# A change to a kernel

A Trainium2 kernel in raw Bass. Each change is traced through the code before it is run; then its result is given, and at the end why.

## The inputs

From the reference program:

~~~python
D_MODEL = 1024
BATCH = 1
SEQ = 512
DEPTH = 1
N_META = 16
HEAD_DIM = 64
SB_HEADS = D_MODEL // (2 * HEAD_DIM)
RW_HEADS = D_MODEL // (2 * HEAD_DIM)
SB_WIDTH = SB_HEADS * HEAD_DIM
RW_WIDTH = RW_HEADS * HEAD_DIM
DECAY_LORA = 64
AAA_LORA = 64
GATE_LORA = 128
RW_SHIFT_WIDTH = 3 * RW_WIDTH + DECAY_LORA + AAA_LORA + GATE_LORA
P_IN = 3 * SB_WIDTH + RW_SHIFT_WIDTH + 2 * D_MODEL
D_FF = -(-8 * D_MODEL // (3 * 256)) * 256
Q_BLOCK = 128
RMS_EPS = 1e-6
GN_EPS = 64e-5
kernel_name = 'hybrid_stickbreak_rwkv7_block'
_drawn_inputs = setup_inputs
def setup_inputs(seed: int = 0) -> dict:
    key = jax.random.key(seed)
    ks = jax.random.split(key, 26)
    nrm = lambda k, shape, s: jax.random.normal(k, shape, jnp.float32) * s
    L = DEPTH
    return {
        'x': nrm(ks[0], (BATCH, SEQ, D_MODEL), 1.0),
        'meta_tokens': nrm(ks[1], (N_META, D_MODEL), 1.0),
        'norm_mix_pre': 1.0 + nrm(ks[2], (L, D_MODEL), 0.05),
        'norm_mix_post': 1.0 + nrm(ks[3], (L, D_MODEL), 0.05),
        'w_in': nrm(ks[4], (L, D_MODEL, P_IN), D_MODEL ** -0.5),
        'rw_shift_mu': jax.random.uniform(ks[5], (L, RW_SHIFT_WIDTH), jnp.float32),
        'rw_decay_up': nrm(ks[6], (L, DECAY_LORA, RW_WIDTH), 0.5 * DECAY_LORA ** -0.5),
        'rw_decay_base': jax.random.uniform(ks[7], (L, RW_WIDTH), jnp.float32, -6.0, -1.0),
        'rw_aaa_up': nrm(ks[8], (L, AAA_LORA, RW_WIDTH), AAA_LORA ** -0.5),
        'rw_aaa_base': nrm(ks[9], (L, RW_WIDTH), 0.1),
        'rw_gate_up': nrm(ks[10], (L, GATE_LORA, RW_WIDTH), GATE_LORA ** -0.5),
        'rw_k_k': 0.85 + nrm(ks[11], (L, RW_WIDTH), 0.1),
        'rw_k_a': 1.0 + nrm(ks[12], (L, RW_WIDTH), 0.1),
        'rw_r_k': nrm(ks[13], (L, RW_HEADS, HEAD_DIM), 0.1),
        'rw_ln_gain': 1.0 + nrm(ks[14], (L, RW_WIDTH), 0.05),
        'rw_ln_bias': nrm(ks[15], (L, RW_WIDTH), 0.02),
        'w_branch_sb': nrm(ks[16], (L, SB_WIDTH, D_MODEL), SB_WIDTH ** -0.5),
        'w_branch_rw': nrm(ks[17], (L, RW_WIDTH, D_MODEL), RW_WIDTH ** -0.5),
        'w_out': nrm(ks[18], (L, D_MODEL, D_MODEL), D_MODEL ** -0.5),
        'norm_ffn_pre': 1.0 + nrm(ks[19], (L, D_MODEL), 0.05),
        'norm_ffn_post': 1.0 + nrm(ks[20], (L, D_MODEL), 0.05),
        'w_ffn_gate': nrm(ks[21], (L, D_MODEL, D_FF), D_MODEL ** -0.5),
        'w_ffn_up': nrm(ks[22], (L, D_MODEL, D_FF), D_MODEL ** -0.5),
        'w_ffn_down': nrm(ks[23], (L, D_FF, D_MODEL), D_FF ** -0.5),
    }
def setup_inputs(seed=0):
    import zlib
    import numpy as np
    out = dict(_drawn_inputs(seed))
    spreads = {}
    factors = {'rw_decay_up': 5.002, 'rw_aaa_base': 2.815, 'rw_ln_bias': 5.548}
    for name, (base, spread) in spreads.items():
        noise = np.random.default_rng([zlib.crc32(name.encode()), seed]).standard_normal(out[name].shape)
        drawn = base * np.exp(spread * noise) if base else spread * noise
        out[name] = __import__('jax').numpy.asarray(drawn.astype(out[name].dtype))
    for name, factor in factors.items():
        out[name] = (out[name] * factor).astype(out[name].dtype)
    return out
~~~

## The kernel

This version passes the check below. Parts that the changes do not touch are left out, as marked.

~~~python
from contextlib import ExitStack
import concourse.bass as bass
from concourse import mybir
F32 = mybir.dt.float32
F32R = mybir.dt.float32r
U8 = mybir.dt.uint8
ALU = mybir.AluOpType
ACT = mybir.ActivationFunctionType
P = 128
D = 1024
SEQ = 512
META = 16
T = META + SEQ
HALF = T // 2
KT = D // P
HD = 64
PAIRS = 4
C = 64
PAD = C - META
NC_ = 1 + SEQ // C
TP = NC_ * C
LEVELS = 6
DFF = 2816
FT = DFF // P
QB = SEQ // P
RMS_EPS = 1e-6
GN_EPS = 64e-5
DEC = 0.6065306597126334
BIG_Z = 40.0
N_ZERO = 3
HIDDEN = -1e30
SQ, SK, SV, RR, RK, RV, XWA, XG, GSB, GRW = 0, 4, 8, 12, 16, 20, 24, 25, 26, 34
V_MU, V_DB, V_AB, V_KK, V_KA, V_RK, V_LG, V_LB = 0, 14, 18, 22, 26, 30, 34, 38
NVEC = 42
K_ID, K_TRI, K_CTRI, K_BLK, K_LT, K_LE, K_IST, K_RST = 0, 128, 256, 384, 512, 576, 640, 704
NK = K_RST + T
NB = LEVELS * C
RAW = 4
SPL = 2
BLOCKS = (4, 0, 1, 2, 3)
ORDER = [("xwa", XWA, 0), ("xg", XG, 0)]
# ... lines 42 to 44 left out
N_IN = len(ORDER)
AHEAD = 3
MERGE = []
# ... lines 48 to 52 left out
U_MIX = N_IN
U_OUT = U_MIX + 3 * KT
U_FFN = U_OUT + KT
U_DOWN = U_FFN + 2 * FT
N_UNITS = U_DOWN + FT
N_FFN_LOOP = 2 * FT // RAW
assert U_FFN % SPL == 0 and 2 * FT % RAW == 0 and RAW % SPL == 0
PREP_PE = ["decay", "aaa", "norm"]
PREP_ACT = ["sig", "ksq", "aaa", "inc", "inv", "exc", "rnorm"]
PREP_DVE = ["csum", "max", "recip", "kkn", "a", "bneg", "b", "k_a", "kmod", "rk"]
PREP_POOL = ["csum_x", "kk", "chunk", "r", "k"]
INV_ITEMS = {"A": (["A"], [], ["aab", "xt0", "arb"], ["ixt"]),
# ... lines 65 to 67 left out
SEQ_ITEMS = {"B": ([], [], [], ["bh"]),
# ... lines 69 to 71 left out
             "Z": (["Z"], ["z"], [], []),
             "SA": (["SA"], ["sa"], ["decay"], []),
             "S": (["OUT", "S"], ["out"], ["s"], [])}
ATT_ITEMS = {**{f"Q{_j}": ([f"Q{_j}"], [f"z{_j}"], [], [f"m{_j}"] if _j < 4 else []) for _j in range(5)},
             "M": ([], [], ["min1", "min0"], []),
             "E1": ([], ["exp1"], [], []), "E0": ([], ["exp0"], [], []),
             "L1": ([], ["ln1"], ["max1"], []), "L0": ([], ["ln0"], ["max0"], []),
             "H1": ([], [], ["hi1", "lo1"], []), "H0": ([], [], ["hi0", "lo0"], []),
             **{f"C{_j}": ([f"C{_j}"], [], [f"s{_j}"], []) for _j in range(5)},
             "V1": ([], ["w1"], [], []), "V0": ([], ["w0", "wm"], [], []),
             "O": (["O"], ["o"], [], [])}
ITEMS = {"inv": INV_ITEMS, "seq": SEQ_ITEMS, "att": ATT_ITEMS}
POST_ITEMS = {"mean": (["mean0", "mean1"], ["sq0", "sq1"], ["centre0", "centre1"], []),
              "var": (["var0", "var1"], ["root0", "root1"], ["recip0", "recip1"], []),
              "gate": (["gate0", "gate1"], ["gain0", "gain1"], ["norm0", "norm1"], ["bonus0", "bonus1"]),
              "out": ([], ["hi0", "hi1"], ["out0", "out1"], ["lo0", "lo1"])}
LATE = [("osb", 0), ("mean", 0), ("unit", 0), ("unit", 1), ("var", 0), ("mean", 1), ("unit", 2), ("gate", 0),
        ("out", 0), ("unit", 3), ("var", 1), ("unit", 4), ("gate", 1), ("out", 1), ("unit", 5)]
LATE += [("unit", i) for i in range(2 * AHEAD, len(MERGE))]
POST_PE, POST_ACT, POST_DVE, POST_POOL = (
    [("post", r, step) for item, r in LATE if item in POST_ITEMS for step in POST_ITEMS[item][e]] for e in range(4))
OUT_ORDER = (3, 0, 1, 2)
DOWN_ORDER = (2, 3, 0, 1)
HELD = 6
U_HELD = N_UNITS - HELD
def tail_steps(lists):
    return [f"{s}{t - i}" for t in range(QB + len(lists) - 1) for i, steps in enumerate(lists)
            if 0 <= t - i < QB for s in steps]
TAIL_1_ACT = ["sq0", "root0", "sq1", "root1", "sq_f0", "root_f0", "sq_f1", "root_f1",
              "sq2", "root2", "sq_f2", "root_f2", "sq3", "root3", "sq_f3", "root_f3"]
TAIL_1 = ["rec0", "z0", "res0", "rec1", "z1", "res1", "rec_f0", "xn0", "rec_f1", "xn1",
          "rec2", "z2", "res2", "rec_f2", "xn2", "rec3", "z3", "res3", "rec_f3", "xn3"]
TAIL_FFN = ["silu", "act", "hi", "lo"]
TAIL_2_ACT = tail_steps([["sq_a", "sq_b", "root"]])
TAIL_2 = tail_steps([["gain_a", "mean_a", "gain_b", "rec", "res_a", "res_b"]])
FFN_AT = len(TAIL_1)
LAST_AT = FFN_AT + FT * len(TAIL_FFN)
def after(steps, n, step):
    return n * len(steps) + steps.index(step) + 1
def mixing_order():
    heads = 2 * PAIRS
    att = [("att", 0, f"Q{j}") for j in range(5)]
    for h in range(heads):
# ... lines 115 to 142 left out
MIXING = mixing_order()
LAST_C = NC_ - 1
LEFT_OUT = [("seq", LAST_C, s) for s in ("T0", "T1", "S", "bh", "kh", "decay", "s")]
MIX_PE, MIX_ACT, MIX_DVE, MIX_POOL = (
    [(kind, n, step) for kind, n, item in MIXING for step in ITEMS[kind][item][e] if (kind, n, step) not in LEFT_OUT]
    for e in range(4))
def upto(steps, kind, n, step):
    return steps.index((kind, n, step)) + 1
def build(nc, x, meta, w_in, w_sb, w_rw, w_out, w_g, w_u, w_d, decay_up, aaa_up, gate_up,
          vecs, g_mix_pre, g_mix_post, g_ffn_pre, g_ffn_post, kf, kb, out):
    with ExitStack() as ctx:
        def sem(name):
            return ctx.enter_context(nc.semaphore(name))
# ... lines 156 to 158 left out
        def sb(name, shape, dt=F32):
            size = 1
            for n in shape[1:]:
                size *= n
            size *= 1 if dt == U8 else 4
            t = nc.alloc_sbuf_tensor_at(name, shape, dt, offset=cursor[0])
            cursor[0] += (size + 31) // 32 * 32
            assert cursor[0] <= end, (name, cursor[0], end)
            return t
# ... lines 168 to 183 left out
        h_hi = sb("h_hi", [P, KT, T], F32R)
        h_lo = sb("h_lo", [P, KT, T], F32R)
# ... lines 186 to 234 left out
        def st(name):
            return sb(name, [P, PAIRS, C])
# ... lines 237 to 243 left out
        NS = 1280 + SEQ
# ... lines 245 to 252 left out
        mg_hi = sb("merged_hi", [P, KT, SEQ], F32R)
        mg_lo = sb("merged_lo", [P, KT, SEQ], F32R)
# ... lines 255 to 267 left out
        def at(offset, name, shape, dt=F32):
            cursor[0] = offset
            return sb(name, shape, dt)
# ... lines 271 to 274 left out
        ztok = [at(ffn_at + n, f"z_tok{b}", [P, D]) for b, n in enumerate((20480, 53504, 57600, 78080))]
# ... lines 276 to 285 left out
        psum = ctx.enter_context(nc.psum_tensor("psum", [P, 8, 512], F32))
        def bank(b, n=512):
            return psum[:, b, 0:n]
        def both(b):
            return psum[:, b:b + 2, 0:HALF]
        def halves(ap):
            return ap.rearrange("p (a b) -> p a b", a=2)
        def quads(b, n):
            return psum[:, b, 0:PAIRS * n].rearrange("p (q n) -> p q n", q=PAIRS)
# ... lines 295 to 303 left out
        w_split = sem("w_split")
        w_used = sem("w_used")
# ... lines 306 to 310 left out
        n_hi = sem("norm_hi")
        n_lo = sem("norm_lo")
# ... lines 313 to 331 left out
        mrg_dve = sem("merge_dve")
# ... lines 333 to 337 left out
        tail_dve = sem("tail_dve")
        f_sig = sem("ffn_sig")
        stored = sem("stored")
        block = ctx.enter_context(nc.Block())
        def tile_of(w, f):
            return w[:, f * P:(f + 1) * P].rearrange("(k p) n -> p k n", p=P)
        def raw3(u, k=KT):
            return raw[u % RAW][:, 0:k * P].rearrange("p (k n) -> p k n", k=k)
        def load_unit(sp, u):
            if u >= RAW:
                sp.wait_ge(w_split, u - RAW + 1)
            if u < U_MIX:
                sp.dma_start(raw3(u), tile_of(w_in, ORDER[u][1])).then_inc(w_in_raw[u % RAW], 16)
            elif u < U_OUT:
                kind, j = MERGE[u - U_MIX]
                if kind == "branch":
                    half = KT // 2
                    sp.dma_start(raw3(u)[:, 0:half], tile_of(w_sb, j)).then_inc(w_in_raw[u % RAW], 16)
                    sp.dma_start(raw3(u)[:, half:KT], tile_of(w_rw, j)).then_inc(w_in_raw[u % RAW], 16)
                else:
                    f = (GSB if kind == "gate_sb" else GRW) + j
                    sp.dma_start(raw3(u), tile_of(w_in, f)).then_inc(w_in_raw[u % RAW], 16)
            elif u < U_FFN:
                k = u - U_OUT
                sp.dma_start(raw[u % RAW][:], w_out[k * P:(k + 1) * P, :]).then_inc(w_in_raw[u % RAW], 16)
            else:
                k = u - U_DOWN
                sp.dma_start(raw[u % RAW][:], w_d[k * P:(k + 1) * P, :]).then_inc(w_in_raw[u % RAW], 16)
        def split(u):
            if U_OUT + SPL <= u < U_FFN:
                return o_hi[u - U_OUT - SPL], o_lo[u - U_OUT - SPL]
            if U_HELD <= u < N_UNITS - SPL:
                return held_hi[u - U_HELD], held_lo[u - U_HELD]
            return w_hi[u % SPL], w_lo[u % SPL]
        def landed(u):
            n = sum(1 + (U_MIX <= v < U_OUT and MERGE[v - U_MIX][0] == "branch")
                    for v in range(u % RAW, u + 1, RAW))
            return 16 * n
        def hi_unit(act, u):
            act.wait_ge(w_in_raw[u % RAW], landed(u))
            if SPL <= u < U_OUT + SPL or U_FFN + SPL <= u < U_HELD:
                act.wait_ge(w_used, u - SPL + 1)
            elif U_FFN <= u < U_FFN + SPL:
                act.wait_ge(w_used, u - KT + 1)
            elif u >= N_UNITS - SPL:
                act.wait_ge(w_used, u - HELD + 1)
            nc.scalar.activation(split(u)[0][:], raw[u % RAW][:], ACT.Copy).then_inc(w_hi_done, 1)
        def lo_unit(dve, u):
            dve.wait_ge(w_hi_done, u + 1)
            hi, lo = split(u)
            nc.vector.tensor_sub(lo[:], raw[u % RAW][:], hi[:].bitcast(F32)).then_inc(w_split, 1)
        def products(u, w0, outs, xh, xl, kts, last=False):
            hi, lo = w_hi[u % SPL], w_lo[u % SPL]
            n = 0
            total = 3 * len(kts)
            for i, k in enumerate(kts):
                for w, xs in ((hi, xh), (hi, xl), (lo, xh)):
                    for o, (c0, c1) in outs:
                        mm = nc.tensor.matmul(o, w[:, (w0 + i) * P:(w0 + i + 1) * P], xs[:, k, c0:c1],
                                              start=(n == 0), stop=(n == total - 1))
                    n += 1
            return mm
        WIDTH = [SEQ - P * j for j in range(QB)] + [SEQ]
        OFF = [sum(WIDTH[:j]) for j in range(QB + 1)]
        KEYS = [(META + P * j, P) for j in range(QB)] + [(0, META)]
        PART = (slice(0, NS // 2), slice(NS // 2, NS))
        I0, I1 = (0, 2), (1, 3)
        S0, S1 = 4, 5
        CBANK, QBANK = 6, 7
        def cols(c):
            return slice(c * C, (c + 1) * C)
        def head(h):
            return slice(h * C, (h + 1) * C)
        def y_of(p):
            return ar[:, 0, p, C:TP]
        @block.sync
        def _(sp):
            sp.dma_start(xb[4][0:META, :], meta).then_inc(x_in[4], 16)
            sp.dma_start(xb[0][:], x[0:P, :]).then_inc(x_in[0], 16)
            sp.dma_start(g_row[:], g_mix_pre.to_broadcast([P, D])).then_inc(gain_in, 16)
            sp.dma_start(ident, kf[:, K_ID:K_ID + P]).then_inc(ident_in, 16)
            for b in range(1, QB):
                sp.dma_start(xb[b][:], x[b * P:(b + 1) * P, :]).then_inc(x_in[b], 16)
            load_unit(sp, 0)
            sp.dma_start(vrow[:], vecs).then_inc(vec_in, 16)
            load_unit(sp, 1)
            for dst, src in ((masks_f[:], kb), (consts[:, K_TRI:NK], kf[:, K_TRI:NK]), (lora[0:64, :], decay_up),
                             (lora[64:P, :], aaa_up), (gup[:], gate_up)):
                sp.dma_start(dst, src).then_inc(const_in, 16)
            for u in range(2, U_FFN):
                load_unit(sp, u)
                if u == U_FFN - 3:
                    sp.wait_ge(w_used, U_OUT)
                    sp.wait_ge(mrg_dve, 4 * KT)
                    for i, g in enumerate((g_mix_post, g_ffn_pre, g_ffn_post)):
                        sp.dma_start(grows[:, i, :], g.to_broadcast([P, D])).then_inc(rows_in, 16)
                    for b in OUT_ORDER:
                        sp.dma_start(resid[:, b, :], x[b * P:(b + 1) * P, :]).then_inc(resid_in, 16)
            with sp.Fori(0, N_FFN_LOOP) as i:
                for s in range(RAW):
                    sp.wait_ge(w_split, i * RAW + (U_FFN + s - RAW + 1))
                    f = i * (RAW // 2) + s // 2
                    w = (w_g, w_u)[s % 2]
                    sl = (U_FFN + s) % RAW
                    sp.dma_start(raw[sl][:, :].rearrange("p (k n) -> p k n", k=KT),
                                 w.rearrange("(k p) n -> p k n", p=P)[:, :, bass.ds(f * P, P)]
                                 ).then_inc(w_in_raw[sl], 16)
            for u in range(U_DOWN, N_UNITS):
                load_unit(sp, u)
            for n, b in enumerate(DOWN_ORDER):
                for h, part in enumerate("ab"):
                    sp.wait_ge(tail_dve, LAST_AT + TAIL_2.index(f"res_{part}{n}") + 1)
                    sp.dma_start(out[b * P:(b + 1) * P, 512 * h:512 * h + 512],
                                 resid[:, b, 512 * h:512 * h + 512]).then_inc(stored, 16)
            sp.wait_ge(stored, 32 * QB)
        @block.gpsimd
        def _(pool):
            g = nc.gpsimd
            def lo_beside(us):
                for u in us:
                    pool.wait_ge(w_hi_done, u + 1)
                    g.tensor_sub(w_lo[u % SPL][:], raw[u % RAW][:], w_hi[u % SPL][:].bitcast(F32)).then_inc(w_split, 1)
            lo_beside([0])
            pool.wait_ge(const_in, 16 * 5)
# ... lines 462 to 517 left out
            for item, r in LATE:
                for q in range(2):
# ... lines 520 to 524 left out
                    if item == "out":
                        pool.wait_ge(post_act, upto(POST_ACT, "post", r, f"hi{q}"))
                        g.tensor_sub(orw_lo[:, p, :], yo[q][:], orw_hi[:, p, :].bitcast(F32)).then_inc(post_pool, 1)
        def gate_no(i):
            kind, j = MERGE[i]
            return 2 * j + (kind == "gate_rw")
        def norm_cols(b):
            return (0, META) if b == 4 else (META + P * b, P)
        @block.scalar
        def _(act):
            s_ = nc.scalar
            def norm_hi(n, width, c0, b=None):
                b = n % 4 if b is None else b
                for h in range(2):
                    act.wait_ge(n_tp, n + h + 1)
                    s_.activation(h_hi[:, 4 * h:4 * h + 4, c0:c0 + width], quads(b + h, width),
                                  ACT.Copy).then_inc(n_hi, 1)
            def square(i):
                b = BLOCKS[i]
                n = META if b == 4 else P
                act.wait_ge(x_in[b], 16)
                s_.activation(xn[b][0:n, :], xb[b][0:n, :], ACT.Square,
                              accum_out=small[0:n, b:b + 1]).then_inc(n_sq, 1)
            def root(i):
                b = BLOCKS[i]
                act.wait_ge(n_dve, 2 * i + 3)
                s_.activation(small[:, 24 + b:25 + b], small[:, 16 + b:17 + b], ACT.Sqrt).then_inc(n_rs, 1)
# ... lines 552 to 673 left out
            for kind, i in LATE:
# ... lines 675 to 680 left out
                if kind == "mean":
                    for q in range(2):
                        act.wait_ge(post_dve, upto(POST_DVE, "post", i, f"centre{q}"))
                        if i:
                            act.wait_ge(post_pe, upto(POST_PE, "post", i - 1, f"var{q}"))
                        s_.activation(ysq[q][:], y_of(2 * i + q), ACT.Square).then_inc(post_act, 1)
                if kind == "var":
                    for q in range(2):
# ... lines 689 to 703 left out
                if kind == "unit":
                    u = U_MIX + i
                    what, j = MERGE[i]
                    act.wait_ge(w_used, u + 1)
                    if what == "branch":
                        hi_unit(act, u + 2)
                        act.wait_ge(mrg_dve, 4 * j + 3)
                        s_.activation(mg_hi[:, j, :], mrg_t[0][:], ACT.Copy).then_inc(mrg_hi, 1)
                    else:
                        n = gate_no(i)
                        if j >= AHEAD:
                            act.wait_ge(mrg_dve, 4 * (j - AHEAD) + 2)
                        s_.activation(sig_t[n % (2 * AHEAD)][:], bank(n % 2), ACT.Sigmoid).then_inc(gate_out, 1)
                        hi_unit(act, u + 2)
            for k in range(KT - 2):
                hi_unit(act, U_OUT + k + 2)
            def tail_root(block, count):
                act.wait_ge(tail_act, count)
                s_.activation(small[:, 16 + block:17 + block], small[:, block:block + 1], ACT.Sqrt,
                              bias=small[:, 6:7], scale=1.0 / D).then_inc(tail_act, 1)
            def tail_square(block, t, count):
                if t < QB - 1:
                    act.wait_ge(blocks_done, t + 1)
                else:
                    act.wait_ge(w_used, U_FFN)
                s_.activation(ztok[block][:], psum[:, 2 * block:2 * block + 2, :], ACT.Square,
                              accum_out=small[:, block:block + 1]).then_inc(tail_act, 1)
                tail_root(block, count)
            act.wait_ge(eps_ok, 1)
            def out_square(n):
                tail_square(OUT_ORDER[n], n, TAIL_1_ACT.index(f"sq{n}") + 1)
            def ffn_square(n):
                b = OUT_ORDER[n]
                act.wait_ge(tail_dve, TAIL_1.index(f"res{n}") + 1)
                s_.activation(ztok[b][:], resid[:, b, :], ACT.Square,
                              accum_out=small[:, b:b + 1]).then_inc(tail_act, 1)
                tail_root(b, TAIL_1_ACT.index(f"sq_f{n}") + 1)
            def out_hi(n):
                norm_hi(10 + 2 * n, P, P * OUT_ORDER[n], 2 * OUT_ORDER[n])
            out_square(0)
            out_square(1)
            ffn_square(0)
            ffn_square(1)
            out_square(2)
            out_hi(0)
            out_hi(1)
            ffn_square(2)
            hi_unit(act, U_FFN)
            hi_unit(act, U_FFN + 1)
            out_square(3)
            out_hi(2)
            ffn_square(3)
            out_hi(3)
            with act.Fori(0, N_FFN_LOOP) as i:
                for s in range(RAW):
                    u0 = U_FFN + s
                    act.wait_ge(w_used, i * RAW + (u0 + 1))
                    if s % 2 == 0:
                        t = s // 2
                        act.wait_ge(tail_dve, i * (2 * len(TAIL_FFN)) + (FFN_AT + (t - 2) * len(TAIL_FFN) + 1))
                        s_.activation(ffn_t[t][:], bank(2 * t), ACT.Sigmoid).then_inc(f_sig, 1)
                    v = u0 + 2
                    act.wait_ge(w_in_raw[v % RAW], i * 16 + landed(v))
# ... lines 767 to 769 left out
            for t, b in enumerate(DOWN_ORDER):
# ... lines 771 to 774 left out
                act.wait_ge(tail_act, len(TAIL_1_ACT) + TAIL_2_ACT.index(f"sq_b{t}") + 1)
                act.wait_ge(tail_dve, LAST_AT + TAIL_2.index(f"mean_a{t}") + 1)
                s_.activation(small[:, 16 + b:17 + b], small[:, 8 + b:9 + b], ACT.Sqrt,
                              bias=small[:, 12 + b:13 + b], scale=1.0 / D).then_inc(tail_act, 1)
        @block.vector
        def _(dve):
            v_ = nc.vector
            def norm_lo(n, width, c0, b=None):
                b = n % 4 if b is None else b
                for h in range(2):
                    dve.wait_ge(n_hi, n + h + 1)
                    v_.tensor_sub(h_lo[:, 4 * h:4 * h + 4, c0:c0 + width], quads(b + h, width),
                                  h_hi[:, 4 * h:4 * h + 4, c0:c0 + width].bitcast(F32)).then_inc(n_lo, 1)
            def mean(i):
                b = BLOCKS[i]
                dve.wait_ge(n_sq, i + 1)
                v_.tensor_scalar(small[:, 8 + b:9 + b], small[:, b:b + 1], 1.0 / D, RMS_EPS,
                                 ALU.mult, ALU.add).then_inc(n_dve, 1)
                dve.wait_ge(n_dve, 2 * i + 2)
                v_.reciprocal(small[:, 16 + b:17 + b], small[:, 8 + b:9 + b]).then_inc(n_dve, 1)
# ... lines 795 to 809 left out
            norm_lo(8, norm_cols(3)[1], norm_cols(3)[0])
            dve.wait_ge(w_split, 1)
            lo_unit(dve, 1)
            dve.wait_ge(vec_ok, 1)
# ... lines 814 to 818 left out
            for u, (kind, f, p) in enumerate(ORDER):
# ... lines 820 to 841 left out
                if q - 1 in range(PAIRS) and step == 0:
                    dve.wait_ge(bonus_pe, q)
                    m = HALF - META
                    v_.tensor_mul(bonus[:, q - 1, 0:m], psum[:, 6, META:HALF], vv[:, q - 1, C:C + m])
                    v_.tensor_mul(bonus[:, q - 1, m:SEQ], psum[:, 7, 0:HALF], vv[:, q - 1, C + m:TP]).then_inc(bonus_dve, 1)
                if q in range(PAIRS) and step == 1:
                    dve.wait_ge(prep_pe, after(PREP_PE, q, "norm"))
                    v_.tensor_scalar(halves(ksq[:]), both(4), 1e-24, None, ALU.max).then_inc(prep_dve, 1)
                    dve.wait_ge(prep_dve, after(PREP_DVE, q, "max"))
                    v_.reciprocal(rnorm[:], ksq[:]).then_inc(prep_dve, 1)
# ... lines 852 to 872 left out
            def pairs_of(ap):
                return ap.unsqueeze(1).to_broadcast([P, PAIRS, ap.shape[1]])
            for kind, n, s in MIXING:
# ... lines 876 to 916 left out
                if kind == "att" and s[0] == "H":
                    part = PART[int(s[1])]
                    dve.wait_ge(mix_dve, upto(MIX_DVE, "att", h, f"max{s[1]}"))
                    v_.tensor_copy(sp_hi[:, part], sp_[:, part]).then_inc(mix_dve, 1)
                    dve.wait_ge(mix_dve, upto(MIX_DVE, "att", h, f"hi{s[1]}"))
                    v_.tensor_sub(sp_lo[:, part], sp_[:, part], sp_hi[:, part].bitcast(F32)).then_inc(mix_dve, 1)
                if kind == "att" and s[0] == "C":
# ... lines 924 to 929 left out
            for kind, i in LATE:
                if kind == "mean":
                    for q in range(2):
                        dve.wait_ge(post_pe, upto(POST_PE, "post", i, f"mean{q}"))
                        y = y_of(2 * i + q)
                        v_.scalar_tensor_tensor(y, bank(4 + q), -1.0 / HD, y, ALU.mult, ALU.add).then_inc(post_dve, 1)
                if kind == "var":
                    for q in range(2):
# ... lines 938 to 944 left out
                if kind == "out":
                    for q in range(2):
                        dve.wait_ge(post_pool, upto(POST_POOL, "post", i, f"bonus{q}"))
                        dve.wait_ge(post_pe, upto(POST_PE, "post", i, f"gate{q}"))
                        if i:
                            dve.wait_ge(post_pool, upto(POST_POOL, "post", i - 1, f"lo{q}"))
                        v_.tensor_mul(yo[q][:], bank(2 + 2 * i + q), y_of(2 * i + q)).then_inc(post_dve, 1)
                if kind == "unit":
                    u = U_MIX + i
                    what, j = MERGE[i]
                    lo_unit(dve, u + 2)
                    if what == "branch":
                        n = 2 * j
                        dve.wait_ge(w_used, u + 1)
                        dve.wait_ge(gate_out, n + 2)
                        if j:
                            dve.wait_ge(mrg_dve, 4 * j)
                        b = 2 + 2 * (j % 2)
                        v_.tensor_mul(mrg_t[0][:], bank(b), sig_t[n % (2 * AHEAD)][:]).then_inc(mrg_dve, 1)
                        v_.tensor_mul(mrg_t[1][:], bank(b + 1), sig_t[(n + 1) % (2 * AHEAD)][:]).then_inc(mrg_dve, 1)
                        dve.wait_ge(mrg_dve, 4 * j + 2)
                        v_.tensor_add(mrg_t[0][:], mrg_t[0][:], mrg_t[1][:]).then_inc(mrg_dve, 1)
                        dve.wait_ge(mrg_hi, j + 1)
                        v_.tensor_sub(mg_lo[:, j, :], mrg_t[0][:], mg_hi[:, j, :].bitcast(F32)).then_inc(mrg_dve, 1)
            for k in range(KT - 2):
                lo_unit(dve, U_OUT + k + 2)
            def inverse(b, roots):
                dve.wait_ge(tail_act, roots)
                v_.reciprocal(small[:, 24 + b:25 + b], small[:, 16 + b:17 + b]).then_inc(tail_dve, 1)
            def normed(b, row, rec):
                dve.wait_ge(tail_dve, rec)
                v_.scalar_tensor_tensor(ztok[b][:].rearrange("p (a n) -> p a n", a=2), psum[:, 2 * b:2 * b + 2, :],
                                        small[:, 24 + b:25 + b], grows[:, row, :].rearrange("p (a n) -> p a n", a=2),
                                        ALU.mult, ALU.mult).then_inc(tail_dve, 1)
            def add_residual(b, z):
                dve.wait_ge(tail_dve, z)
                v_.tensor_add(resid[:, b, :], resid[:, b, :], ztok[b][:]).then_inc(tail_dve, 1)
            def out_norm(n):
                b = OUT_ORDER[n]
                inverse(b, TAIL_1_ACT.index(f"root{n}") + 1)
                normed(b, 0, TAIL_1.index(f"rec{n}") + 1)
                add_residual(b, TAIL_1.index(f"z{n}") + 1)
            def ffn_norm(n):
                b = OUT_ORDER[n]
                inverse(b, TAIL_1_ACT.index(f"root_f{n}") + 1)
                dve.wait_ge(tail_dve, TAIL_1.index(f"rec_f{n}") + 1)
                v_.scalar_tensor_tensor(ztok[b][:], resid[:, b, :], small[:, 24 + b:25 + b],
                                        grows[:, 1, :], ALU.mult, ALU.mult).then_inc(tail_dve, 1)
            def out_lo(n):
                norm_lo(10 + 2 * n, P, P * OUT_ORDER[n], 2 * OUT_ORDER[n])
            dve.wait_ge(rows_in, 48)
            dve.wait_ge(resid_in, 16 * QB)
            out_norm(0)
            out_norm(1)
            ffn_norm(0)
            ffn_norm(1)
            out_norm(2)
            out_lo(0)
            out_lo(1)
            ffn_norm(2)
            lo_unit(dve, U_FFN)
            lo_unit(dve, U_FFN + 1)
            out_norm(3)
            out_lo(2)
            ffn_norm(3)
            out_lo(3)
            with dve.Fori(0, N_FFN_LOOP) as i:
                per = 2 * len(TAIL_FFN)
                for s in range(RAW):
                    u0 = U_FFN + s
                    v = u0 + 2
                    dve.wait_ge(w_hi_done, i * RAW + (v + 1))
                    v_.tensor_sub(w_lo[v % SPL][:], raw[v % RAW][:], w_hi[v % SPL][:].bitcast(F32)).then_inc(w_split, 1)
                    if s % 2 == 1:
                        t = s // 2
                        at = FFN_AT + t * len(TAIL_FFN)
                        dve.wait_ge(f_sig, i * 2 + (t + 1))
                        v_.tensor_mul(ffn_t[t][:], bank(2 * t), ffn_t[t][:]).then_inc(tail_dve, 1)
                        dve.wait_ge(tail_dve, i * per + (at + 1))
                        v_.tensor_mul(ffn_u[t][:], bank(2 * t + 1), ffn_t[t][:]).then_inc(tail_dve, 1)
                        dve.wait_ge(tail_dve, i * per + (at + 2))
                        tile = i * 2 + t
                        v_.tensor_scalar(act_hi[:, bass.ds(tile, 1), :], ffn_u[t][:].unsqueeze(1), 1.0, None,
                                         ALU.mult).then_inc(tail_dve, 1)
                        dve.wait_ge(tail_dve, i * per + (at + 3))
                        v_.tensor_tensor(act_lo[:, bass.ds(tile, 1), :], ffn_u[t][:].unsqueeze(1),
                                         act_hi[:, bass.ds(tile, 1), :].bitcast(F32),
                                         ALU.subtract).then_inc(tail_dve, 1)
            for k in range(2, FT):
                lo_unit(dve, U_DOWN + k)
            for t, b in enumerate(DOWN_ORDER):
                for h, part in enumerate("ab"):
                    c = slice(512 * h, 512 * h + 512)
                    dve.wait_ge(tail_act, len(TAIL_1_ACT) + TAIL_2_ACT.index(f"sq_{part}{t}") + 1)
                    v_.tensor_mul(ztok2[b][:, c], psum[:, 2 * b + h, :], grows[:, 2, c]).then_inc(tail_dve, 1)
                    if h == 0:
                        v_.tensor_scalar(small[:, 12 + b:13 + b], small[:, b:b + 1], 1.0 / D, RMS_EPS,
                                         ALU.mult, ALU.add).then_inc(tail_dve, 1)
                inverse(b, len(TAIL_1_ACT) + TAIL_2_ACT.index(f"root{t}") + 1)
                dve.wait_ge(tail_dve, LAST_AT + TAIL_2.index(f"rec{t}") + 1)
                for h in range(2):
                    c = slice(512 * h, 512 * h + 512)
                    v_.scalar_tensor_tensor(resid[:, b, c], ztok2[b][:, c], small[:, 24 + b:25 + b], resid[:, b, c],
                                            ALU.mult, ALU.add).then_inc(tail_dve, 1)
        @block.tensor
        def _(pe):
            t_ = nc.tensor
            def norm_transpose(n, src, width, b=None):
                for h in range(2):
                    if b is None and n >= 4:
                        pe.wait_ge(n_lo, n + h - 3)
                    for k in range(4):
                        f = (4 * h + k) * P
                        mm = t_.transpose(quads((n % 4 if b is None else b) + h, width)[:, k, :], src[0:width, f:f + P],
                                          ident[0:width, 0:width])
                    mm.then_inc(n_tp, 1)
            pe.wait_ge(ident_in, 16)
            for i, b in enumerate(BLOCKS):
                pe.wait_ge(n_x, i + 1)
                norm_transpose(2 * i, xn[b][:, :], META if b == 4 else P)
            pe.wait_ge(vec_in, 16)
            t_.transpose(psum[:, 7, 0:NVEC], vrow[:], ident[0:NVEC, 0:NVEC]).then_inc(vec_tp, 1)
            pe.wait_ge(n_lo, 10)
            pe.wait_ge(vec_ok, 1)
            for u, (kind, f, p) in enumerate(ORDER):
                pe.wait_ge(w_split, u + 1)
                if u >= 2:
                    pe.wait_ge(in_out, u - 1)
# ... lines 1073 to 1075 left out
                else:
                    outs = [(bank(b, HALF), (0, HALF)), (bank(b + 1, HALF), (HALF, T))]
                products(u, 0, outs, h_hi, h_lo, range(KT)).then_inc(w_used, 1)
                q, step = divmod(u - 5, 4)
                hv = ((0, HALF), (HALF, T))
                if u == 2:
                    pe.wait_ge(const_in, 16 * 5)
                if q in range(PAIRS) and step == 0:
# ... lines 1084 to 1086 left out
                    for i, (c0, c1) in enumerate(hv):
                        mm = t_.matmul(bank(4 + i, HALF), lora[0:64, q * P:q * P + P], twx[0:64, c0:c1], start=True, stop=True)
                    mm.then_inc(prep_pe, 1)
                if q - 1 in range(PAIRS) and step == 0:
                    pe.wait_ge(prep_dve, after(PREP_DVE, q - 1, "rk"))
                    for i, (c0, c1) in enumerate(hv):
                        mm = t_.matmul(bank(6 + i, HALF), blk, rkp[:, c0:c1], start=True, stop=True)
                    mm.then_inc(bonus_pe, 1)
                if q in range(PAIRS) and step == 1:
                    if q:
# ... lines 1097 to 1121 left out
            def heads(outs, terms):
                for p in range(PAIRS):
                    for i, (w, m) in enumerate(terms):
                        for hd in (head(0), head(1)):
                            mm = t_.matmul(outs[hd, p, :], w(hd, p), m(hd, p), start=(i == 0), stop=(i == len(terms) - 1))
                return mm
            def whole(t):
                return lambda hd, p: t[hd, p, :]
            def identity(hd, p):
                return st_id[hd, :]
            LAST = LEVELS - 1
            pe.wait_ge(tri_ok, 1)
            for kind, n, s in MIXING:
# ... lines 1135 to 1174 left out
                if kind == "seq" and s == "Z":
# ... lines 1176 to 1178 left out
                    a_c = lambda hd, p: ar[hd, 0, p, cols(c)]
                    heads(quads(S0, C), [(a_c, whole(s_st)), (whole(aak), whole(v_tm))][0 if c else 1:]).then_inc(mix_pe, 1)
                if kind == "seq" and s == "SA":
                    pe.wait_ge(mix_act, upto(MIX_ACT, "seq", c, "z"))
                    pe.wait_ge(mix_dve, upto(MIX_DVE, "inv", c, f"xt{LAST}"))
                    heads(quads(S1, C), [(whole(xt[c % 3]), whole(z_st))]).then_inc(mix_pe, 1)
                    if c == LAST_C:
                        products(U_MIX, 0, [(bank(0), (META, T))], h_hi, h_lo, range(KT)).then_inc(w_used, 1)
                if kind == "seq" and s == "S":
                    pe.wait_ge(mix_act, upto(MIX_ACT, "seq", c, "sa"))
                    r_c = lambda hd, p: ar[hd, 1, p, cols(c)]
                    heads(quads(S0, C), [(whole(s_st), r_c), (whole(v_tm), whole(ark)),
                                         (whole(sa_st), whole(arb[c % 3]))][0 if c else 1:]).then_inc(mix_pe, 1)
                    if c == LAST_C:
                        continue
                    heads(quads(S1, C), [(whole(bh), whole(sa_st)), (whole(kh), whole(v_tm))]).then_inc(mix_pe, 1)
                if kind == "att":
# ... lines 1196 to 1208 left out
                    if s[0] == "C":
# ... lines 1210 to 1220 left out
                        for part in (sp_hi, sp_lo):
                            mm = t_.matmul(psum[0:kn, CBANK, SEQ - WIDTH[j]:SEQ], tri_r[0:kn, 0:kn],
                                           part[0:kn, OFF[j]:OFF[j] + WIDTH[j]], start=(j == 3 and part is sp_hi),
                                           stop=(j == 4 and part is sp_lo), skip_group_check=True)
                        mm.then_inc(mix_pe, 1)
                    if s == "O":
                        ps = psum[rows, QBANK, :]
# ... lines 1228 to 1231 left out
                        for j in range(QB):
                            mm = t_.matmul(ps[:, SEQ - WIDTH[j]:SEQ], vtok[:, j, vc], z_h[:, OFF[j]:OFF[j] + WIDTH[j]],
                                           start=False, stop=(j == QB - 1))
                        mm.then_inc(mix_pe, 1)
            for kind, i in LATE:
                if kind == "osb":
                    pe.wait_ge(mix_act, len(MIX_ACT))
                    pe.wait_ge(mix_dve, len(MIX_DVE))
                if kind == "mean":
                    for q in range(2):
                        if i:
                            pe.wait_ge(post_dve, upto(POST_DVE, "post", i - 1, f"centre{q}"))
                        t_.matmul(bank(4 + q), blk, y_of(2 * i + q), start=True, stop=True).then_inc(post_pe, 1)
                if kind == "var":
                    for q in range(2):
                        pe.wait_ge(post_act, upto(POST_ACT, "post", i, f"sq{q}"))
                        if i:
                            pe.wait_ge(post_act, upto(POST_ACT, "post", i - 1, f"root{q}"))
                        t_.matmul(bank(6 + q), blk, ysq[q][:], start=True, stop=True).then_inc(post_pe, 1)
                if kind == "gate":
                    for q in range(2):
                        if i:
                            pe.wait_ge(post_dve, upto(POST_DVE, "post", i, f"centre{q}"))
                        f0 = (2 * i + q) * P
                        t_.matmul(bank(2 + 2 * i + q), gup[:, f0:f0 + P], sg[:, META:T], start=True, stop=True).then_inc(post_pe, 1)
                if kind == "unit":
                    u = U_MIX + i
                    what, j = MERGE[i]
                    if i == 0:
                        continue
                    pe.wait_ge(w_split, u + 1)
                    if what == "branch":
                        if j == 0:
                            pe.wait_ge(osb_l, 1)
                        if j >= 2:
                            pe.wait_ge(mrg_dve, 4 * (j - 2) + 2)
                        b = 2 + 2 * (j % 2)
                        products(u, 0, [(bank(b), (0, SEQ))], osb_hi, osb_lo, range(PAIRS))
                        if j == 0:
                            pe.wait_ge(post_dve, len(POST_DVE))
                            pe.wait_ge(post_pool, len(POST_POOL))
                        products(u, PAIRS, [(bank(b + 1), (0, SEQ))], orw_hi, orw_lo, range(PAIRS)).then_inc(w_used, 1)
                    else:
                        n = gate_no(i)
                        if n >= 2:
                            pe.wait_ge(gate_out, n - 1)
                        products(u, 0, [(bank(n % 2), (META, T))], h_hi, h_lo, range(KT)).then_inc(w_used, 1)
            def block_products(u, k, b, hi, lo, hs, n):
                wh, wl = split(u)
                for i, (xs, w) in enumerate(((hi, wh), (hi, wl), (lo, wh))):
                    for h in hs:
                        mm = t_.matmul(bank(2 * b + h), xs[:, k, P * b:P * b + P], w[:, 512 * h:512 * h + 512],
                                       start=(k == 0 and i == 0), stop=(k == n - 1 and i == 2))
                return mm
            def activated(k, b):
                if k == 0 and b == 2:
                    pe.wait_ge(tail_dve, FFN_AT + (FT - 2) * len(TAIL_FFN))
                if k == 0 and b == 0:
                    pe.wait_ge(tail_dve, LAST_AT)
            pe.wait_ge(gate_out, 2 * KT)
            def out_block(k, b):
                return block_products(U_OUT + k, k, b, mg_hi, mg_lo, range(2), KT)
            def out_transpose(n):
                pe.wait_ge(tail_dve, TAIL_1.index(f"xn{n}") + 1)
                norm_transpose(10 + 2 * n, ztok[OUT_ORDER[n]][:, :], P, 2 * OUT_ORDER[n])
            for k in range(KT):
                pe.wait_ge(w_split, U_OUT + k + 1)
                pe.wait_ge(mrg_dve, 4 * (k + 1))
                for b in OUT_ORDER[:2]:
                    mm = out_block(k, b)
                    if k == KT - 1:
                        mm.then_inc(blocks_done, 1)
            for k in range(KT):
                mm = out_block(k, OUT_ORDER[2])
            mm.then_inc(blocks_done, 1)
            out_transpose(0)
            out_transpose(1)
            for k in range(KT):
                out_block(k, OUT_ORDER[3]).then_inc(w_used, 1)
            out_transpose(2)
            out_transpose(3)
            pe.wait_ge(n_lo, 18)
            with pe.Fori(0, N_FFN_LOOP) as i:
                per = 2 * len(TAIL_FFN)
                for s in range(RAW):
                    u = U_FFN + s
                    t = s // 2
                    pe.wait_ge(w_split, i * RAW + (u + 1))
                    step = 1 + s % 2
                    pe.wait_ge(tail_dve, i * per + (FFN_AT + (t - 2) * len(TAIL_FFN) + step))
                    products(u, 0, [(bank(s), (0, SEQ))], h_hi, h_lo, range(KT)).then_inc(w_used, 1)
            early, late = DOWN_ORDER[:2], DOWN_ORDER[2:]
            turns = [(k, b) for bs in (early, late) for k in range(2) for b in bs] + \
                    [(k, b) for k in range(2, FT - HELD) for b in DOWN_ORDER]
            for k, b in turns:
                if b == DOWN_ORDER[0]:
                    pe.wait_ge(w_split, U_DOWN + k + 1)
                activated(k, b)
                mm = block_products(U_DOWN + k, k, b, act_hi, act_lo, range(2), FT)
                if b == DOWN_ORDER[-1]:
                    mm.then_inc(w_used, 1)
            for b in DOWN_ORDER:
                for h in range(2):
                    for k in range(FT - HELD, FT):
                        if b == DOWN_ORDER[0] and h == 0:
                            pe.wait_ge(w_split, U_DOWN + k + 1)
                        mm = block_products(U_DOWN + k, k, b, act_hi, act_lo, (h,), FT)
                    mm.then_inc(blocks_done, 1)
def tables():
    import numpy as np
    i = np.arange(P)
    row, col = i[:, None], i[None, :]
# ... lines 1344 to 1357 left out
def kernel(**inputs):
# ... lines 1359 to 1374 left out
    args = [nc.dram_tensor(f"in_{n}", v.shape, mybir.dt.from_np(v.dtype), kind="ExternalInput").ap()
            for n, v in arrays.items()]
    out = nc.dram_tensor("out", (SEQ, D), F32, kind="ExternalOutput").ap()
# ... lines 1378 to 1381 left out
~~~

## The check

Each version is built for the chip and then run in the instruction-level simulator with its race detector on. The run must end, and the outputs must be finite and agree with the reference within bounds. A version can fail by a data race, a semaphore race, a deadlock, NaN or inf, wrong values, a read of memory that it has not written, or a refusal by the build. The simulator fills memory that was never written with NaN and refuses most reads of bytes that still belong to an earlier tile. The race detector takes semaphore waits and drains, with what follows from them, as order. Queue order serves between TensorE's matmuls and transposes, except in the row-tile case below; on another engine it does not order a compute instruction's write after an earlier compute instruction's read, whatever the distance. It also counts as data races, when nothing orders them, two engines on one PSUM bank and 32-partition quadrant, reads included; two matmuls from different row tiles of one tiling mode into one bank and quadrant; and two Pool instructions in which different Q7 cores both read or both write the same 16 partitions, the cores being counted from each operand's start partition. A wait on an engine's compute instruction covers its earlier compute instructions. Most reads of SBUF or PSUM bytes last written under another tensor's name are refused, padding included.

## Change 1, to the kernel above

~~~diff
--- before.py
+++ after.py
@@ -90,7 +90,9 @@
 LATE += [("unit", i) for i in range(2 * AHEAD, len(MERGE))]
 POST_PE, POST_ACT, POST_DVE, POST_POOL = (
     [("post", r, step) for item, r in LATE if item in POST_ITEMS for step in POST_ITEMS[item][e]] for e in range(4))
-OUT_ORDER = (3, 0, 1, 2)
+OUT_ORDER = (0, 1, 2, 3)
+FIRST = 3 * P
+OUT_BANKS = (6, 0, 2, 4)
 DOWN_ORDER = (2, 3, 0, 1)
 HELD = 6
 U_HELD = N_UNITS - HELD
@@ -426,7 +428,7 @@
                 sp.dma_start(dst, src).then_inc(const_in, 16)
             for u in range(2, U_FFN):
                 load_unit(sp, u)
-                if u == U_FFN - 3:
+                if u == U_FFN - 1:
                     sp.wait_ge(w_used, U_OUT)
                     sp.wait_ge(mrg_dve, 4 * KT)
                     for i, g in enumerate((g_mix_post, g_ffn_pre, g_ffn_post)):
@@ -726,7 +728,7 @@
                     act.wait_ge(blocks_done, t + 1)
                 else:
                     act.wait_ge(w_used, U_FFN)
-                s_.activation(ztok[block][:], psum[:, 2 * block:2 * block + 2, :], ACT.Square,
+                s_.activation(ztok[block][:], psum[:, OUT_BANKS[block]:OUT_BANKS[block] + 2, :], ACT.Square,
                               accum_out=small[:, block:block + 1]).then_inc(tail_act, 1)
                 tail_root(block, count)
             act.wait_ge(eps_ok, 1)
@@ -739,7 +741,7 @@
                               accum_out=small[:, b:b + 1]).then_inc(tail_act, 1)
                 tail_root(b, TAIL_1_ACT.index(f"sq_f{n}") + 1)
             def out_hi(n):
-                norm_hi(10 + 2 * n, P, P * OUT_ORDER[n], 2 * OUT_ORDER[n])
+                norm_hi(10 + 2 * n, P, P * OUT_ORDER[n], OUT_BANKS[OUT_ORDER[n]])
             out_square(0)
             out_square(1)
             ffn_square(0)
@@ -973,7 +975,7 @@
                 v_.reciprocal(small[:, 24 + b:25 + b], small[:, 16 + b:17 + b]).then_inc(tail_dve, 1)
             def normed(b, row, rec):
                 dve.wait_ge(tail_dve, rec)
-                v_.scalar_tensor_tensor(ztok[b][:].rearrange("p (a n) -> p a n", a=2), psum[:, 2 * b:2 * b + 2, :],
+                v_.scalar_tensor_tensor(ztok[b][:].rearrange("p (a n) -> p a n", a=2), psum[:, OUT_BANKS[b]:OUT_BANKS[b] + 2, :],
                                         small[:, 24 + b:25 + b], grows[:, row, :].rearrange("p (a n) -> p a n", a=2),
                                         ALU.mult, ALU.mult).then_inc(tail_dve, 1)
             def add_residual(b, z):
@@ -991,7 +993,7 @@
                 v_.scalar_tensor_tensor(ztok[b][:], resid[:, b, :], small[:, 24 + b:25 + b],
                                         grows[:, 1, :], ALU.mult, ALU.mult).then_inc(tail_dve, 1)
             def out_lo(n):
-                norm_lo(10 + 2 * n, P, P * OUT_ORDER[n], 2 * OUT_ORDER[n])
+                norm_lo(10 + 2 * n, P, P * OUT_ORDER[n], OUT_BANKS[OUT_ORDER[n]])
             dve.wait_ge(rows_in, 48)
             dve.wait_ge(resid_in, 16 * QB)
             out_norm(0)
@@ -1276,11 +1278,11 @@
                         if n >= 2:
                             pe.wait_ge(gate_out, n - 1)
                         products(u, 0, [(bank(n % 2), (META, T))], h_hi, h_lo, range(KT)).then_inc(w_used, 1)
-            def block_products(u, k, b, hi, lo, hs, n):
+            def block_products(u, k, b, hi, lo, hs, n, at=None):
                 wh, wl = split(u)
                 for i, (xs, w) in enumerate(((hi, wh), (hi, wl), (lo, wh))):
                     for h in hs:
-                        mm = t_.matmul(bank(2 * b + h), xs[:, k, P * b:P * b + P], w[:, 512 * h:512 * h + 512],
+                        mm = t_.matmul(bank((2 * b if at is None else at) + h), xs[:, k, P * b:P * b + P], w[:, 512 * h:512 * h + 512],
                                        start=(k == 0 and i == 0), stop=(k == n - 1 and i == 2))
                 return mm
             def activated(k, b):
@@ -1290,10 +1292,10 @@
                     pe.wait_ge(tail_dve, LAST_AT)
             pe.wait_ge(gate_out, 2 * KT)
             def out_block(k, b):
-                return block_products(U_OUT + k, k, b, mg_hi, mg_lo, range(2), KT)
+                return block_products(U_OUT + k, k, b, mg_hi, mg_lo, range(2), KT, OUT_BANKS[b])
             def out_transpose(n):
                 pe.wait_ge(tail_dve, TAIL_1.index(f"xn{n}") + 1)
-                norm_transpose(10 + 2 * n, ztok[OUT_ORDER[n]][:, :], P, 2 * OUT_ORDER[n])
+                norm_transpose(10 + 2 * n, ztok[OUT_ORDER[n]][:, :], P, OUT_BANKS[OUT_ORDER[n]])
             for k in range(KT):
                 pe.wait_ge(w_split, U_OUT + k + 1)
                 pe.wait_ge(mrg_dve, 4 * (k + 1))
@@ -1309,17 +1311,27 @@
             for k in range(KT):
                 out_block(k, OUT_ORDER[3]).then_inc(w_used, 1)
             out_transpose(2)
+            pe.wait_ge(n_lo, 16)
+            for s in range(2):
+                pe.wait_ge(w_split, U_FFN + s + 1)
+                products(U_FFN + s, 0, [(bank(s, FIRST), (0, FIRST))], h_hi, h_lo, range(KT))
             out_transpose(3)
             pe.wait_ge(n_lo, 18)
-            with pe.Fori(0, N_FFN_LOOP) as i:
+            for s in range(2):
+                products(U_FFN + s, 0, [(psum[:, s, FIRST:SEQ], (FIRST, SEQ))], h_hi, h_lo, range(KT)).then_inc(w_used, 1)
+            def ffn_unit(i, s):
                 per = 2 * len(TAIL_FFN)
-                for s in range(RAW):
-                    u = U_FFN + s
-                    t = s // 2
-                    pe.wait_ge(w_split, i * RAW + (u + 1))
-                    step = 1 + s % 2
-                    pe.wait_ge(tail_dve, i * per + (FFN_AT + (t - 2) * len(TAIL_FFN) + step))
-                    products(u, 0, [(bank(s), (0, SEQ))], h_hi, h_lo, range(KT)).then_inc(w_used, 1)
+                ahead, t = s // RAW, s % RAW // 2
+                u = U_FFN + s
+                pe.wait_ge(w_split, i * RAW + (u + 1))
+                step = 1 + s % 2
+                pe.wait_ge(tail_dve, i * per + (FFN_AT + ahead * per + (t - 2) * len(TAIL_FFN) + step))
+                products(u, 0, [(bank(s % RAW), (0, SEQ))], h_hi, h_lo, range(KT)).then_inc(w_used, 1)
+            with pe.Fori(0, N_FFN_LOOP - 1) as i:
+                for s in range(2, RAW + 2):
+                    ffn_unit(i, s)
+            for s in range(2, RAW):
+                ffn_unit(N_FFN_LOOP - 1, s)
             early, late = DOWN_ORDER[:2], DOWN_ORDER[2:]
             turns = [(k, b) for bs in (early, late) for k in range(2) for b in bs] + \
                     [(k, b) for k in range(2, FT - HELD) for b in DOWN_ORDER]
~~~

### Trace

1. Hunks in order.
 - `OUT_ORDER` becomes (0, 1, 2, 3). `FIRST` = 384 and `OUT_BANKS` = (6, 0, 2, 4) are new.
 - Sync: the gain-row and `resid` loads move from after unit `U_FFN - 3` to after `U_FFN - 1`. Semaphores `w_used`, `mrg_dve`, `rows_in`, `resid_in`; buffers `grows`, `resid`, `raw`.
 - Scalar `tail_square` and `out_hi`, vector `normed` and `out_lo`, tensor `out_block` and `out_transpose`: bank `2 * b` becomes `OUT_BANKS[b]`.
 - `block_products` gets `at=None`; the down projection keeps `2 * b`.
 - Tensor: units `U_FFN` and `U_FFN + 1` are peeled out of the loop and cut at column 384, the first part going before `out_transpose(3)`. The loop becomes 10 trips of s = 2..5, plus two units after it.

2. Bank map. Position n formerly used blocks 3, 0, 1, 2, so banks 6-7, 0-1, 2-3, 4-5. Now n uses blocks 0, 1, 2, 3 with `OUT_BANKS` 6, 0, 2, 4: the same pair at each n. All six users of the out-projection banks were altered, and every `out_block` call passes `OUT_BANKS[b]`. Entry to these banks after the merge therefore keeps its waits (`gate_out` 2·KT, `mrg_dve` 4(k+1)) on the same banks. The left operand stays `xs[:, k, P * b:P * b + P]`, and `small`, `resid` and the `h_hi` columns are indexed by block everywhere, so the rows stay matched.

3. Does the moved sync block drop an order that units `U_FFN - 2` and `U_FFN - 1` relied on? Formerly their loads followed `sp.wait_ge(w_used, U_OUT)` and `sp.wait_ge(mrg_dve, 4 * KT)`, and `hi_unit` has no `w_used` wait for `U_OUT + 2 <= u < U_FFN`, so `o_hi[4]` and `o_hi[5]` inherited that order. Now load `U_FFN - 2` = `U_OUT + 6` waits `w_split >= U_OUT + 3`. That increment is vector's `lo_unit(dve, U_OUT + 2)`, placed after the whole LATE loop, hence after merge step 4·KT; a wait on a compute instruction covers that engine's earlier compute instructions. It also follows scalar's `hi_unit(U_OUT + 2)`, and scalar has by then passed `act.wait_ge(w_used, u + 1)` for u = `U_OUT - 1`. Both dropped orders still hold through `w_split`.

4. Can the later row loads deadlock? Vector waits `rows_in` 48 and `resid_in` 64 after its last `lo_unit(U_OUT + 7)`. That unit's load is now issued before the two sync waits. Those need only merge work on tensor and vector. No cycle; `grows` and `resid` are written under the same waits, only later.

5. `pe.wait_ge(n_lo, 16)` before `out_transpose(3)`. `n_lo` is 10 after the first norm, then 12, 14, 16 after `out_lo(0..2)`. Vector reaches `out_lo(2)` after `out_norm(3)`, which needs scalar's `root3`, which needs `w_used >= U_FFN`, that is, the eight `out_block(k, 3)` increments already issued. `out_lo(2)` also needs `out_hi(2)`, fed by `out_transpose(2)`, also issued. Nothing in this chain needs `out_transpose(3)`. It ends.

6. Weights of the peeled units. `w_split >= U_FFN + 1` and `U_FFN + 2` come from `lo_unit(dve, U_FFN)` and its successor, ahead of `out_norm(3)`. Scalar's `hi_unit` for them waits `w_used` `U_OUT + 1` and `U_OUT + 2`, the increments of `out_block(0, 3)` and `out_block(1, 3)`, the last readers of `w_hi[0]` and `w_hi[1]`. Both splits exist before the first part reads them. The next overwrite, unit `U_FFN + 2`, waits `w_used >= U_FFN + 1`, and that increment now sits only on the second part. Is a slot freed between the parts? No: the first part has no `then_inc`.

7. First part's operands and banks. It reads `h_hi` and `h_lo` columns 0:384, which are blocks 0, 1, 2 = n 0, 1, 2, all complete at `n_lo` 16. It writes banks 0 and 1, last holding n = 1's transposes, read by `norm_hi` and `norm_lo` at `n_hi`/`n_lo` 13-14. Sixteen covers both, since each `norm_lo` waits on `n_hi`. Scalar and vector then work on banks 4-5 and on `resid`. Scalar's write of columns 384:512 waits on `n_tp` from `out_transpose(3)`, issued after the first part, so it cannot overlap those reads either.

8. PSUM flags. The first group in bank s runs 24 matmuls with start and stop. The second, at `psum[:, s, FIRST:SEQ]`, starts with a clear. The Trainium skill's PSUM page says the first matmul clears the bits of the whole 2 KiB bank but not the data, and harm arises only if an earlier group accumulates again. The first group has stopped. Columns 0:384 keep their sums, and the second group overwrites then accumulates only 384:512. Does a later read of columns with cleared bits get refused? The four transposes into one bank in `norm_transpose`, read together, have this same shape, and the page ties the bits to accumulation rather than reads. Widths 384 and 128 fit a bank.

9. Consumers. Scalar's sigmoid on bank 0 waits `w_used >= U_FFN + 1`, after both parts. Vector's `bank(1)` read is ordered by `dve.wait_ge(w_hi_done, i * RAW + (v + 1))`: at s = 1, v = `U_FFN + 3`, whose hi split waits `w_used >= U_FFN + 2`. Sigmoid therefore also follows `out_transpose(3)`, so `ffn_t` and `act_hi` cannot overwrite any token buffer early, whatever the order of blocks.

10. Loop arithmetic. `N_FFN_LOOP` = 11, `per` = 8. Trip i = 0: s = 2, 3 are units 2, 3 on banks 2, 3, waiting `tail_dve` 17 and 18; s = 4, 5 are units 4, 5 on banks 0, 1, waiting 20 + 8 - 8 + 1 = 21 and 22, the two multiplies that read banks 0 and 1 for the first pair. Trip 5: s = 4 is unit 24, wait 20 + 40 + 1 = 61, matching the old trip 6, s = 0. Trip 9: s = 5 is unit 41. The tail with i = 10 does units 42 and 43, waiting 97 and 98. `w_used` grows by 2 + 40 + 2 = 44. Slot parity holds because 4i is even. The old waits 13 and 14 for units 0 and 1 are gone, but `n_lo` 16 comes after `res3`, step 18 on vector.

11. Down projection: its first banks 4-7 are free after `n_lo` 18, and `activated` and `turns` are unaltered. The parameter named `at` shadows a helper used only at allocation; harmless.

12. Token buffers. `ztok[0..3]` are tied to blocks, so their first writes move: `ztok[0]` from n = 1 to 0, `ztok[1]` from 2 to 1, `ztok[2]` from 3 to 2, and `ztok[3]` from 0 to 3. `ztok[2]` at offset 57600 is now written after `blocks_done` 3 rather than `w_used >= U_FFN`, while block 3's matmuls may still read `mg_hi`, `mg_lo` and the `o_hi`/`o_lo` tiles. Do those bytes overlap? The lines placing `ffn_at` and the out-weight tiles are left out, so this cannot be settled. Offset 57600 directly follows `ztok[1]`'s 4096 bytes, and `ztok[1]` was already written while the last block ran. Tenants finished by the merge are dead before `blocks_done` 1.

13. Weighing. No printed line gives a fault. The riskiest new access is the split product into banks 0-1 ahead of `out_transpose(3)`; `pe.wait_ge(n_lo, 16)` closes it, with `w_used` withheld until the second part. What remains open is the earlier write of `ztok[2]` over unseen layout, which would be a data race if it overlapped live operands. The forecast is a pass.

Verdict before the run: it passes the check (chance of passing: 79 in 100).

### Result

The version passed the check. It also gave the right result on a Trainium2 chip.

## Why change 1 passed

A near version failed with a data race:

~~~text
PsumBankConflict: PSUM bank conflict (core 0): PE WRITE(psum) and the earlier DVE READ(psum) both use PSUM bank 2, partitions 0-31, and nothing orders them: the earlier instruction is DVE instruction #416 and engine PE is only synchronized with DVE instructions through #415.
Prior Instruction I-2751 : DVE TensorTensor wait:S[merge_dve]>=24 out=[dt.float32@merge_t0_155_set:[[512, 128], [1, 512]]] in=[dt.float32@psum_set+1024:[[4096, 128], [1, 512]], dt.float32@sig_t0_149_set:[[512, 128], [1, 512]]] op=AluOpType.mult  update:S[merge_dve]++1
[cut]
~~~

From that version to this one (the hunks that bear on the fault; 4 others are left out):

~~~diff
--- before.py
+++ after.py
@@ -93,4 +93,5 @@
 OUT_ORDER = (0, 1, 2, 3)
 FIRST = 3 * P
+OUT_BANKS = (6, 0, 2, 4)
 DOWN_ORDER = (2, 3, 0, 1)
 HELD = 6
@@ -1278,9 +1279,9 @@
                             pe.wait_ge(gate_out, n - 1)
                         products(u, 0, [(bank(n % 2), (META, T))], h_hi, h_lo, range(KT)).then_inc(w_used, 1)
-            def block_products(u, k, b, hi, lo, hs, n):
+            def block_products(u, k, b, hi, lo, hs, n, at=None):
                 wh, wl = split(u)
                 for i, (xs, w) in enumerate(((hi, wh), (hi, wl), (lo, wh))):
                     for h in hs:
-                        mm = t_.matmul(bank(2 * b + h), xs[:, k, P * b:P * b + P], w[:, 512 * h:512 * h + 512],
+                        mm = t_.matmul(bank((2 * b if at is None else at) + h), xs[:, k, P * b:P * b + P], w[:, 512 * h:512 * h + 512],
                                        start=(k == 0 and i == 0), stop=(k == n - 1 and i == 2))
                 return mm
@@ -1292,8 +1293,8 @@
             pe.wait_ge(gate_out, 2 * KT)
             def out_block(k, b):
-                return block_products(U_OUT + k, k, b, mg_hi, mg_lo, range(2), KT)
+                return block_products(U_OUT + k, k, b, mg_hi, mg_lo, range(2), KT, OUT_BANKS[b])
             def out_transpose(n):
                 pe.wait_ge(tail_dve, TAIL_1.index(f"xn{n}") + 1)
-                norm_transpose(10 + 2 * n, ztok[OUT_ORDER[n]][:, :], P, 2 * OUT_ORDER[n])
+                norm_transpose(10 + 2 * n, ztok[OUT_ORDER[n]][:, :], P, OUT_BANKS[OUT_ORDER[n]])
             for k in range(KT):
                 pe.wait_ge(w_split, U_OUT + k + 1)
~~~

The likeliest place to break was the first write to banks 2-5 after the merge. Merge branch products use banks `b` and `b + 1`, with `b = 2 + 2 * (j % 2)`, and vector multiplies read them. The `out_block` loop for the first two blocks waits `w_split >= U_OUT + k + 1` and `mrg_dve >= 4 * (k + 1)`, the latter 4 at k = 0; before that loop the last printed merge wait on tensor is 22, at j = 7. At k = 0 the `w_split` wait reaches only vector's `lo_unit(dve, U_OUT)`, which the step of the second-last merge unit issues ahead of any multiply of that step.

The near version kept `2 * b` with order 0, 1, 2, 3, so block 1 entered bank 2 at k = 0. Its message names a vector multiply that waits `merge_dve` >= 24, so j = 6, reading bank 2 and making the count 25. Tensor was synchronized only through #415, one instruction short. The tensor instruction is cut; likely it is `out_block(0, 1)`.

`OUT_BANKS = (6, 0, 2, 4)` puts the first two blocks in 6-7 and 0-1. `pe.wait_ge(gate_out, 2 * KT)`, which is 16, frees 0-1; tensor's wait on all of `post_dve` was passed before, though some users of 6-7 are left out. Banks 2-3 and 4-5 come only after k = 7 waited `mrg_dve` 32. The old order (3, 0, 1, 2) gave this same bank sequence. The rule, one PSUM bank and quadrant shared by two engines without order, is stated in the message; the Trainium skill's PSUM page also calls it a hardware error.

The trace in hindsight. Step 2 decided it: "the same pair at each n" is the property the near version lacked, and it holds. It rested on the old sequence, though; it did not say that banks 2-5 are safe because the waits of the whole k loop (`w_split`, and `mrg_dve` up to 32 at k = 7) precede them, nor who last used 6-7. Step 13 named the split product as riskiest, while the near failure lay in the bank order. Recounted: `n_lo` 12, 14, 16, 18; waits 17, 18, 21, 22, 61, 97, 98; `w_used` growth 44; `res3` at 18. Step 12 rested on left-out layout lines; the pass settles, for the simulator, that the earlier `ztok[2]` write races with nothing, and the correct chip result found no harm either.

To carry over. When reordering output blocks whose PSUM banks follow the block number, list which bank each position enters first and check that the wait before that position, not one later in the loop, covers the last read of that bank by the previous phase.
